# A change to a kernel

A Trainium2 kernel in raw Bass. Each change is traced through the code before it is run; then its result is given, and at the end why.

## The inputs

From the reference program:

~~~python
D_MODEL = 1024
BATCH = 1
SEQ = 256
DEPTH = 2
N_MIXERS = 4
F32 = jnp.float32
ROPE_THETA = 10000.0
DEEPNORM_ALPHA = (2.0 * DEPTH) ** 0.25
DEEPNORM_BETA = (8.0 * DEPTH) ** -0.25
LN_EPS = 1e-5
NEG_INF = -1e30
D_FF = ((8 * D_MODEL + 3 * 256 - 1) // (3 * 256)) * 256
RWKV_HEAD_DIM = 64
RWKV_HEADS = D_MODEL // RWKV_HEAD_DIM
RWKV_LORA_DECAY = 64
RWKV_LORA_ICLR = 64
RWKV_LORA_GATE = 128
RWKV_GN_EPS = 64e-5
GDN_HEAD_DIM = 128
GDN_HEADS = D_MODEL // GDN_HEAD_DIM
GDN_CONV = 4
GDN_CHUNK = 64
GDN_QKV = 3 * GDN_HEADS * GDN_HEAD_DIM
GDN_PROJ = 4 * GDN_HEADS * GDN_HEAD_DIM + 2 * GDN_HEADS
DIFF_HEADS = 8
DIFF_HEAD_DIM = D_MODEL // (2 * DIFF_HEADS)
ATTN_Q_BLOCK = 128
SWA_HEAD_DIM = 64
SWA_Q_HEADS = D_MODEL // SWA_HEAD_DIM
SWA_KV_HEADS = SWA_Q_HEADS // 8
SWA_WINDOW = 128
SWA_QKV = (SWA_Q_HEADS + 2 * SWA_KV_HEADS) * SWA_HEAD_DIM
N_META = 16
BLOCK = 128
SSD_HEADS = 8
SSD_HEAD_DIM = 64
SSD_D = SSD_HEADS * SSD_HEAD_DIM
SSD_GROUPS = 2
SSD_STATE = 64
def setup_inputs(seed=0):
    out = dict(first_inputs(seed))
    for name, value in second_inputs(seed + 1).items():
        if name != "x":
            out[name + "_2"] = value
    return out
def setup_inputs(seed=0):
    import zlib
    import numpy as np
    out = dict(_drawn_inputs(seed))
    spreads = {}
    factors = {'rwkv_w1': 8.0,
     'rwkv_w2': 8.0,
     'rwkv_a0': 5.752,
     'rwkv_k_k': 4.178,
     'rwkv_gn_g': 8.0,
     'rwkv_gn_b': 8.0,
     'gdn_norm_g': 8.0,
     'conv_b_2': 6.205,
     'd_skip_2': 8.0,
     'ssd_norm_g_2': 7.804,
     'fox_f_b_2': 27.984,
     'mla_q_norm_g_2': 8.0,
     'mla_kv_norm_g_2': 8.0}
    for name, (base, spread) in spreads.items():
        noise = np.random.default_rng([zlib.crc32(name.encode()), seed]).standard_normal(out[name].shape)
        drawn = base * np.exp(spread * noise) if base else spread * noise
        out[name] = jnp.asarray(drawn.astype(out[name].dtype))
    for name, factor in factors.items():
        out[name] = (out[name] * factor).astype(out[name].dtype)
    return out
~~~

## The kernel

This version passes the check below. Parts that the changes do not touch are left out, as marked.

~~~python
from contextlib import ExitStack
import numpy as np
import concourse.bass as bass
from concourse import mybir
ALU = mybir.AluOpType
ACT = mybir.ActivationFunctionType
F32 = mybir.dt.float32
F32R = mybir.dt.float32r
AX_X = mybir.AxisListType.X
P = 128
D = 1024
DT = D // P
SEQ = 256
META = 16
TALL = META + SEQ
# ... lines 16 to 20 left out
RING = 5
HIGHS = 3
# ... lines 23 to 26 left out
BANKS = 8
PIECES = [(0, 1), (0, 0)] + [(0, q) for q in range(2, 6)] + [(1, q) for q in range(6)]
FIRST = 2
PIECE_SLABS = 4
ADA_SLABS = len(PIECES) * PIECE_SLABS
# ... lines 32 to 90 left out
def low_by_vector_engine(q):
    n = max(i for i in range(len(STAGES)) if STAGE_AT[i] <= q)
    return STAGES[n] == "ffn" and HIGHS <= q - STAGE_AT[n] < HIGHS + FT
def param_columns():
    cols, at = {}, 0
    def add(name, n):
        nonlocal at
        cols[name] = at
        at += n
# ... lines 100 to 123 left out
    cols["_n"] = at
    return cols
def constants():
    parts, cols, at = [], {}, 0
    def add(name, a):
        nonlocal at
# ... lines 130 to 132 left out
        cols[name] = at
        at += a.shape[1]
# ... lines 135 to 157 left out
    add("half", np.stack([i < 64, i >= 64], 1))
# ... lines 159 to 165 left out
    cols["_n"] = at
    return cols, np.concatenate(parts, 1)
class Counts:
    def __init__(self):
        self.sent, self.taken, self.last = {}, {}, None
    def sig(self, sem):
        self.sent[sem] = self.sent.get(sem, 0) + 1
        self.last = (sem, self.sent[sem])
        return sem
    def nth(self, sem, n=1):
        self.taken[sem] = self.taken.get(sem, 0) + n
        return self.taken[sem]
def first_and_second_block(nc, stream, ada, params, consts, xin, cin, meta, out):
# ... lines 179 to 183 left out
    nv, na, ng = nc.vector, nc.scalar, nc.gpsimd
    with ExitStack() as ctx:
        def sb(name, shape):
            return ctx.enter_context(nc.sbuf_tensor(name, shape, F32))
        def sem(name):
            return ctx.enter_context(nc.semaphore(name))
        ring_at = -(-nc.sbuf_base // 32) * 32
        high_at = ring_at + 4 * RING * BLOCKS * P
        arena_at = high_at + 4 * HIGHS * BLOCKS * P
# ... lines 193 to 196 left out
        ring = over("ring", [P, RING, BLOCKS, P], F32, ring_at)
        ring_low = over("ring_low", [P, RING, BLOCKS, P], F32R, ring_at)
        high = over("high", [P, HIGHS, BLOCKS, P], F32R, high_at)
        ada_ring = over("ada_ring", [P, HIGHS, 2, D], F32, high_at)
# ... lines 201 to 207 left out
        cond = sb("cond", [P, DT])
        one = sb("one", [P, 1])
        acc = sb("acc", [P, 2, D])
# ... lines 211 to 214 left out
        silu_t = sb("silu_t", [P, 2, TALL])
# ... lines 216 to 224 left out
        bank = [ctx.enter_context(nc.psum_tensor(f"bank{b}", [P, 512], F32)) for b in range(BANKS)]
        slab_loaded = [sem(f"slab_loaded{s}") for s in range(RING)]
        slab_used = sem("slab_used")
        inputs_loaded, cond_loaded, consts_loaded = sem("inputs_loaded"), sem("cond_loaded"), sem("consts_loaded")
        ada_loaded = [sem(f"ada_loaded{n}") for n in range(HIGHS)]
        ada_used, first_piece, later_piece = sem("ada_used"), sem("first_piece"), sem("later_piece")
        piece_summed, ada_scaled = sem("piece_summed"), sem("ada_scaled")
        stored = sem("stored")
        high_ready = sem("weights_high_ready")
        low_by_gpsimd, low_by_vector = sem("weights_low_by_gpsimd"), sem("weights_low_by_vector")
        hidden_low = sem("hidden_low")
        input_low, meta_low, a2g = sem("input_low"), sem("meta_low"), sem("meta_high")
        output_ready = sem("output_ready")
        vstep, astep, pool_step = sem("vector_step"), sem("scalar_step"), sem("pool_step")
        full = {r: [sem(f"bank{b}_full_for_{r}") for b in range(BANKS)] for r in ("vector", "scalar")}
        full_for_vector, full_for_scalar = full["vector"], full["scalar"]
        free = {r: [sem(f"bank{b}_free_by_{r}") for b in range(BANKS)] for r in ("vector", "scalar")}
        cond_ready = sem("cond_ready")
        gate_full, silu_ready = sem("gate_full"), sem("silu_ready")
        up_full, hidden_ready = sem("up_full"), sem("hidden_ready")
        resid_ready = sem("resid_ready")
        centered, squared = sem("centered"), sem("squared")
        square_added, base_ready, sums_ready = sem("square_added"), sem("residual_base_ready"), sem("base_sums_ready")
        shift_ready, shift_squared = sem("shift_ready"), sem("shift_squared")
        var_ready, std_ready = sem("var_ready"), sem("std_ready")
        normed, input_high_ready = sem("normed"), sem("input_high_ready")
        lerp_ready, lerp_used = sem("lerp_ready"), sem("lerp_used")
# ... lines 252 to 257 stand in the diff
        def square_sums(T):
            return acc[:, 1, 0:T]
        def slot(i):
            return arena[:, i]
        def tl(i, j, T=SEQ, t0=0):
            return arena[:, i, j, t0:t0 + T]
        def pc(name, j=0, rows=P, width=1):
            return par[0:rows, PC[name] + j:PC[name] + j + width]
        def cm(name, w=P, off=0, rows=P, r0=0):
            return con[r0:rows, CC[name] + off:CC[name] + off + w]
        ident = cm("ident")
# ... lines 269 to 281 left out
        DS = flat(8, 1536, 2048).rearrange("p (n f) -> p n f", n=4)
        XD = flat(6, 0, 1536).rearrange("p (n f) -> p n f", n=3)
        FV = flat(5, 4 * TALL, 4 * TALL + 768).rearrange("p (n f) -> p n f", n=3)
        MV = flat(3, 4 * TALL, 4 * TALL + 768).rearrange("p (n f) -> p n f", n=3)
        CB = flat(9, 0, 864).rearrange("p (g f) -> p g f", g=2)
        PKT = XX[:, :, :, :].rearrange("p a b f -> p (a b f)")[:, 0:864].rearrange("p (n f) -> p n f", n=2)
        def prob(h):
            return arena[:, 2, 4:7] if h % 2 else prob_even
        def decay_col(i, h, sn):
            return TC[0:sn, i, 12 + h:13 + h]
# ... lines 292 to 297 stand in the diff
        def _(sp):
            slabs = -(-len(M) // BLOCKS)
            def ada_slab(a):
                if a >= HIGHS:
                    sp.wait_ge(ada_used, a - HIGHS + 1)
                sp.dma_start(ada_ring[:, a % HIGHS], ada[a]).then_inc(ada_loaded[a % HIGHS], 16)
            def slab(s):
                if s >= RING:
                    sp.wait_ge(slab_used, s - RING + 1)
                sp.dma_start(ring[:, s % RING], stream[s]).then_inc(slab_loaded[s % RING], 16)
            sp.dma_start(cond[:, :], cin).then_inc(cond_loaded, 16)
            for a in range(HIGHS):
                ada_slab(a)
            for dst, src in ((par[:, :], params), (arena[:, XAS, :, META:TALL], xin), (arena[:, US, :, 0:META], meta)):
                sp.dma_start(dst, src).then_inc(inputs_loaded, 16)
            for a in range(HIGHS, FIRST * PIECE_SLABS):
                ada_slab(a)
            slab(0)
            sp.dma_start(con[:, :], consts).then_inc(consts_loaded, 16)
            for s in range(1, RING):
# ... lines 318 to 326 stand in the diff
            for half in range(2):
                js = slice(4 * half, 4 * half + 4)
                sp.wait_ge(output_ready, 4 * half + 4)
                sp.dma_start(out[:, js], arena[:, US, js, META:TALL]).then_inc(stored, 16)
            sp.wait_ge(stored, 32)
        @block.tensor
        def _(eng):
            pe = Counts()
            prev = [None] * BANKS
            at, owed, given_back = [0], [], [0]
            def freed(b):
                r = prev[b] or "vector"
                n = pe.nth(free[r][b], 1 if prev[b] else 0)
                prev[b] = None
                return free[r][b], n
            def mm(o, l, r, start=True, stop_=True, hold=False):
                ins = nc.tensor.matmul(o, l, r, start=start, stop=stop_, skip_group_check=True)
                if owed and not hold:
                    ins.then_inc(owed.pop(0), 1)
                return ins
# ... lines 347 to 351 left out
            def closing(b, reader):
                prev[b] = reader
# ... lines 354 to 359 left out
            def w(key):
                while M[at[0]][0] == "pad":
                    at[0] += 1
                n = at[0]
                assert M[n] == key, (M[n], key)
                s = n // BLOCKS
                if n % BLOCKS == 0:
                    eng.wait_ge(slab_loaded[s % RING], 16 * (s // RING + 1))
                    left(s)
                at[0] += 1
                return ring[:, s % RING, n % BLOCKS, :]
            def split_block(key):
                while M[at[0]][0] == "pad":
                    at[0] += 1
                n = at[0]
# ... lines 375 to 384 left out
                at[0] += 1
                return high[:, q % HIGHS, n % BLOCKS, :], ring_low[:, s % RING, n % BLOCKS, :]
# ... lines 387 to 410 left out
            def project_by_parts(stage, name, layer, n_tiles, T, banks, reader, n0=0, freed_by=None):
                for n in range(n_tiles):
# ... lines 413 to 417 left out
                    prev[b] = freed_by or reader
            def project(name, layer, n_tiles, k_tiles, rhs, T, banks, reader, n0=0, ready=None, final=False, freed_by=None):
                for n in range(n_tiles):
                    b = banks[n % len(banks)]
                    eng.wait_ge(*freed(b))
                    for k in range(k_tiles):
                        if n == 0 and ready is not None:
                            eng.wait_ge(ready, pe.nth(ready))
# ... lines 426 to 429 left out
                    prev[b] = freed_by or reader
                if final:
                    prev[b] = None
# ... lines 433 to 470 left out
            def ffn(name_g, name_u, name_d, layer, T, up0):
# ... lines 472 to 500 left out
                left(at[0] // BLOCKS)
# ... lines 502 to 532 left out
                            if l < levels - 1:
                                mm(bank[2 + p][:, o:o + P], XX[:, u, 1], ZZ[:, u], True, True)
                            m = mm(bank[2 + p][:, o + P:o + 2 * P], ZZ[:, u], XX[:, u, 1], True, True, hold=u % 2)
                            if u % 2:
                                m.then_inc(told(2 + p, "vector"), 1)
            def sum_piece(n, b, ready):
                eng.wait_ge(ready, pe.nth(ready))
                eng.wait_ge(*freed(b))
                for f in range(DT):
                    m = mm(bank[b][:, f:f + 1], acc[:, n % 2, P * f:P * f + P], one[:, :], True, True, hold=f == 7)
# ... lines 543 to 550 stand in the diff
            project("rwkv_k", 0, 8, 8, L[0], SEQ, B4, "scalar", ready=lerp_ready)
            owed.append(lerp_used)
            eng.wait_ge(*freed(4))
            eng.wait_ge(*freed(5))
            for k in range(8):
                wk = w(("w1a1", 0, 0, k))
                eng.wait_ge(lerp_ready, pe.nth(lerp_ready))
                m = mm(bank[4][0:64, 0:SEQ], wk[:, 0:64], L[1](k), k == 0, k == 7, hold=k == 7)
                if k == 7:
                    m.then_inc(told(4, "scalar"), 1)
            owed.append(lerp_used)
            eng.wait_ge(lerp_ready, pe.nth(lerp_ready, 8))
            for k in range(8):
                wk = ring[:, ((at[0] - 8 + k) // BLOCKS) % RING, (at[0] - 8 + k) % BLOCKS, :]
# ... lines 565 to 576 left out
            project("rwkv_r", 0, 8, 8, L[1], SEQ, B4, "scalar", ready=lerp_ready)
            owed.append(lerp_used)
            project("rwkv_v", 0, 8, 8, L[0], SEQ, B4, "scalar", ready=lerp_ready)
            owed.append(lerp_used)
            project("g1", 0, 1, 8, L[1], SEQ, [4], "scalar", ready=lerp_ready, final=True)
            eng.wait_ge(a2p, pe.nth(a2p))
            project("g2", 0, 8, 1, lambda k: small[:, 1, 0:SEQ], SEQ, B4, "scalar", final=True)
            left(PROJ_SLABS)
            eng.wait_ge(consts_loaded, 16)
            eng.wait_ge(a2p, pe.nth(a2p))
            row_sums(9, 4, "vector", "hsel", 16)
            eng.wait_ge(v2p, pe.nth(v2p))
            row_sums(3, 5, "scalar", "hsel", 16)
            eng.wait_ge(v2p, pe.nth(v2p))
# ... lines 591 to 597 stand in the diff
                    ts = slice(P * tau, P * tau + P)
                    b = 4 + tau
                    eng.wait_ge(*freed(b))
                    for n, s in enumerate((8, 4, 6, 5)):
                        m = transpose_to(bank[b][:, P * n:P * n + P], arena[:, s, j, ts], hold=n == 3)
                        if n == 3:
                            m.then_inc(told(b, "scalar"), 1)
                for u in range(4):
                    tau, e = u // 2, u % 2
                    ts = slice(P * tau, P * tau + P)
                    b = 6 + e
                    eng.wait_ge(*freed(b))
                    rows = slice(64 * e, 64 * e + 64)
                    ra = arena[rows, 5:8:2, j, ts]
                    mm(bank[b][:, 0:256], arena[rows, 6, j, ts], ra, True, True)
                    mm(bank[b][:, 256:512], arena[rows, 4, j, ts], ra, True, True, hold=True).then_inc(closing(b, "vector"), 1)
                for p in range(2):
                    eng.wait_ge(v2p, pe.nth(v2p))
                    eng.wait_ge(*freed(2 + p))
                    for u in (2 * p, 2 * p + 1):
                        m = transpose_to(bank[2 + p][:, P * (u % 2):P * (u % 2) + P], XX[:, u, 1], hold=u % 2)
# ... lines 619 to 625 stand in the diff
                    b = 4 + tau
                    eng.wait_ge(*freed(b))
                    for e in range(2):
                        m = mm(bank[b][:, 64 * e:64 * e + 64], GM[:, 2 * tau + e, 256:384],
                               TOK[:, tau, 0, 64 * e:64 * e + 64], True, True, hold=e)
                        if e:
                            m.then_inc(told(b, "scalar"), 1)
                for tau in range(2):
                    eng.wait_ge(a2p, pe.nth(a2p))
                    b = 4 + tau
# ... lines 636 to 686 left out
                           tl(7, j)[:, 64 * c:64 * c + 64], True, True, hold=c == 3)
                    if c == 3:
                        m.then_inc(told(b, "vector"), 1)
            eng.wait_ge(v2p, pe.nth(v2p, 4))
            row_sums(5, 4, "scalar", "hsel", 16)
            eng.wait_ge(a2p, pe.nth(a2p))
            spread(small[0:16, 0, 0:SEQ], "hselT", 16, B4, told)
            eng.wait_ge(a2p, pe.nth(a2p))
            row_sums(3, 5, "vector", "hsel", 16)
            eng.wait_ge(v2p, pe.nth(v2p))
# ... lines 697 to 703 stand in the diff
            norm(SEQ)
            first_four("gdn", [("gdn_in", 0, n) for n in range(4)], SEQ, [told(b, "vector") for b in B4])
            prev[0:4] = ["scalar"] * 4
            eng.wait_ge(*freed(4))
            eng.wait_ge(*freed(5))
            w_high, w_low = split_block(("gdn_ba", 0, 0, 0))
            for k in range(8):
                c = slice(16 * k, 16 * k + 8)
                by_parts(bank[4][0:8, 0:SEQ], w_high[:, c], w_low[:, c], input_high("gdn", k, SEQ),
                         input_rest(k, SEQ), k == 0, k == 7, told(4, "scalar"))
# ... lines 714 to 719 left out
            left(-(-at[0] // BLOCKS))
# ... lines 721 to 821 left out
            QT = ((0, 128), (128, 128), (256, 16))
            def by_packed(o, lhs, rhs, hold):
                for i, (s0, sn) in enumerate(QT):
                    m = mm(o[:, s0:T], lhs(i, sn), rhs[0:sn, PK[i]:PK[i] + T - s0], i == 0, i == 2, hold=hold and i == 2)
                return m
            def mixer(l):
                first_four("mixer", [("mix_in", l, n) for n in range(4)], T, [told(b, "vector") for b in B4])
                prev[0:4] = ["scalar"] * 4
# ... lines 830 to 847 left out
                left(-(-at[0] // BLOCKS))
# ... lines 849 to 854 left out
                for i, (s0, sn) in enumerate(QT):
                    for n, row in enumerate((4, 5)):
                        o = 24 * i + 12 * n
                        m = transpose_to(bank[6][0:sn, o:o + 12], arena[0:12, 9, row, s0:s0 + sn], rows=12,
# ... lines 859 to 863 left out
                for i, (s0, sn) in enumerate(QT):
                    b = (2, 3, 6)[i]
                    eng.wait_ge(*freed(b))
                    for j in range(4):
                        m = transpose_to(bank[b][0:sn, P * j:P * j + P], tl(2, j, T)[:, s0:s0 + sn], hold=j == 3)
                        if j == 3:
                            m.then_inc(closing(b, "vector"), 1)
                for i, (s0, sn) in enumerate(QT):
                    b = (7, 0, 1)[i]
                    eng.wait_ge(*freed(b))
                    for n, (s, j) in enumerate(((4, 2), (4, 3), (5, 2), (5, 3))):
                        m = transpose_to(bank[b][0:sn, P * n:P * n + P], tl(s, j, T)[:, s0:s0 + sn], hold=n == 3)
                        if n == 3:
                            m.then_inc(closing(b, "scalar"), 1)
                for g in range(2):
                    for i, (s0, sn) in enumerate(QT):
# ... lines 880 to 882 left out
                        m = mm(bank[b][0:sn, o:o + T - s0], tl(8, 4 + g, T)[:, s0:s0 + sn],
                               tl(2, 5, T)[:, s0:T], True, True, hold=i != 1)
                        if i != 1:
                            m.then_inc(closing(b, "vector"), 1)
                def decays(h):
                    cum = arena[0:12, 9, 5]
                    for i, (s0, sn) in enumerate(QT):
# ... lines 890 to 892 left out
                        mm(bank[b][0:sn, o:o + T - s0], cm("sel12", sn, P * h, 12), cum[:, s0:T], True, False)
# ... lines 894 to 939 left out
                for h in range(8):
# ... lines 941 to 943 left out
                    for i, (q0, qn) in enumerate(QT):
                        for kb in range(i + 1):
                            k0, kn = QT[kb]
                            b, o = ((4, q0), (5, q0 - P), (5, 144))[kb]
                            m = transpose_to(bank[b][0:kn, o:o + qn], prob(h)[0:qn, i, k0:k0 + kn], rows=qn,
# ... lines 949 to 975 left out
        def _(eng):
            a = Counts()
            act = na.activation
            def norm(T, highs=()):
                act(cols[0:1, 61:62], one[0:1, :], ACT.Sqrt).then_inc(a.sig(astep), 1)
                for j in range(7):
# ... lines 982 to 984 left out
                    to = bank[1 + j % 2][:, 0:T] if j else square_sums(T)
                    act(to, tl(9, j, T), ACT.Square).then_inc(a.sig(squared), 1)
                    if j >= 5 and highs:
                        weights_high(highs[j - 5])
                a.nth(square_added, 2)
                eng.wait_ge(centered, a.nth(centered))
                act(tl(9, 7, T), tl(9, 7, T), ACT.Square).then_inc(a.sig(squared), 1)
                eng.wait_ge(shift_ready, a.nth(shift_ready))
                act(small[:, 0, 0:T], small[:, 0, 0:T], ACT.Square).then_inc(a.sig(shift_squared), 1)
                eng.wait_ge(var_ready, a.nth(var_ready))
                act(small[:, 1, 0:T], small[:, 1, 0:T], ACT.Sqrt).then_inc(a.sig(std_ready), 1)
            def weights_high(q):
                s = HL[q]
                eng.wait_ge(slab_loaded[s % RING], 16 * (s // RING + 1))
# ... lines 999 to 1014 stand in the diff
                    eng.wait_ge(normed, a.nth(normed))
                    if n < len(STAGES):
                        act(input_high(STAGES[n], j, T), tl(9, j, T), ACT.Identity, bias=lnc[:, n, 1, j:j + 1],
                            scale=lnc[:, n, 0, j:j + 1]).then_inc(a.sig(signal), 1)
                        continue
                    act(tl(US, j, T, t0), tl(9, j, T), ACT.Identity, bias=lnc[:, n, 1, j:j + 1],
                             scale=lnc[:, n, 0, j:j + 1]).then_inc(a.sig(signal), 1)
            def ffn(n, T):
                q0 = STAGE_AT[n]
                weights_high(q0 + 2)
                weights_high(q0 + 3)
                for f in range(FT):
# ... lines 1027 to 1029 left out
                    act(silu_t[:, f % 2, 0:T], bank[2 * (f % 3)][:, 0:T], ACT.Silu).then_inc(a.sig(silu_ready), 1)
# ... lines 1031 to 1039 left out
            def copies(n_tiles, banks, dst, func=ACT.Copy, T=SEQ, last=None, **kw):
# ... lines 1041 to 1045 left out
            act(cond[:, :], cond[:, :], ACT.Silu).then_inc(a.sig(cond_ready), 1)
# ... lines 1047 to 1049 left out
            eng.wait_ge(full_for_scalar[4], a.nth(full_for_scalar[4]))
            act(small[0:64, 0, 0:SEQ], bank[4][0:64, 0:SEQ], ACT.Tanh).then_inc(a.sig(a2p), 1)
            eng.wait_ge(full_for_scalar[5], a.nth(full_for_scalar[5]))
            act(small[64:128, 0, 0:SEQ], bank[5][64:128, 0:SEQ], ACT.Copy).then_inc(a.sig(a2p), 1)
            for n in range(8):
                for half, dst in ((0, 5), (1, 6)):
                    b = 2 * (n % 2) + half
                    eng.wait_ge(full_for_scalar[b], a.nth(full_for_scalar[b]))
                    act(tl(dst, n), bank[b][:, 0:SEQ], ACT.Sigmoid, bias=pc("a0" if half else "w0", n)).then_inc(a.sig(free["scalar"][b]), 1)
            for n in range(8):
# ... lines 1060 to 1066 stand in the diff
            copies(8, B4, lambda n: tl(US, n, SEQ, META), last=a2v)
            eng.wait_ge(consts_loaded, 16)
            eng.wait_ge(v2a, a.nth(v2a))
            act(slot(9)[:, :, 0:SEQ], slot(2)[:, :, 0:SEQ], ACT.Square).then_inc(a.sig(a2p), 1)
            eng.wait_ge(v2a, a.nth(v2a))
            act(small[0:16, 2, 0:SEQ], small[0:16, 2, 0:SEQ], ACT.Sqrt).then_inc(a.sig(a2v), 1)
            eng.wait_ge(full_for_scalar[5], a.nth(full_for_scalar[5]))
            act(small[0:16, 1, 0:SEQ], bank[5][0:16, 0:SEQ], ACT.Copy).then_inc(a.sig(free["scalar"][5]), 1)
            eng.wait_ge(v2a, a.nth(v2a))
            act(slot(3)[:, :, 0:SEQ], slot(9)[:, :, 0:SEQ], ACT.Exp, scale=-DECAY_SCALE).then_inc(a.sig(a2v), 1)
            eng.wait_ge(v2a, a.nth(v2a))
# ... lines 1078 to 1091 stand in the diff
                    act(AZ[:, tau, :, 64:128], bank[b][:, 0:P].rearrange("p (n f) -> p n f", n=2), ACT.Copy).then_inc(a.sig(a2p), 1)
                for tau in range(2):
# ... lines 1094 to 1107 stand in the diff
            ffn(0, SEQ)
            norm(SEQ, next_highs(1)), norm_out(1, SEQ)
            weights_high(STAGE_AT[1] + 2)
            rows8 = lambda n, T=SEQ, r=8: arena[0:r, 9, n, 0:T]
            eng.wait_ge(v2a, a.nth(v2a))
            def soft(r, T, alog):
                act(rows8(2, T, r), rows8(1, T, r), ACT.Abs).then_inc(a.sig(astep), 1)
                eng.wait_ge(*a.last)
                act(cols[0:r, 48:49], pc(alog, rows=r), ACT.Exp).then_inc(a.sig(astep), 1)
                act(rows8(2, T, r), rows8(2, T, r), ACT.Exp, scale=-1.0).then_inc(a.sig(a2v), 1)
            for n in range(24):
                b = n % 4
                if n == 3:
                    eng.wait_ge(full_for_scalar[4], a.nth(full_for_scalar[4]))
                    act(rows8(0), bank[4][0:8, 0:SEQ], ACT.Sigmoid).then_inc(a.sig(astep), 1)
                    eng.wait_ge(full_for_scalar[5], a.nth(full_for_scalar[5]))
                    act(rows8(1), bank[5][0:8, 0:SEQ], ACT.Identity, bias=pc("gdn_dtb", rows=8)).then_inc(a.sig(astep), 1)
# ... lines 1125 to 1128 left out
                if n % 2 == 0:
                    weights_high(STAGE_AT[1] + HIGHS + n // 2)
            eng.wait_ge(*a.last)
            act(slot(8)[:, :, 0:SEQ], slot(2)[:, :, 0:SEQ], ACT.Square).then_inc(a.sig(astep), 1)
            act(slot(3)[:, :, 0:SEQ], slot(4)[:, :, 0:SEQ], ACT.Square).then_inc(a.sig(a2p), 1)
            for n in range(24, 32):
# ... lines 1135 to 1137 left out
                if n % 2 == 0 and HIGHS + n // 2 < STAGE_SLABS["gdn"]:
                    weights_high(STAGE_AT[1] + HIGHS + n // 2)
            eng.wait_ge(v2a, a.nth(v2a))
            act(small[0:8, 2, 0:SEQ], small[0:8, 2, 0:SEQ], ACT.Sqrt).then_inc(a.sig(astep), 1)
            act(small[0:8, 1, 0:SEQ], small[0:8, 1, 0:SEQ], ACT.Sqrt).then_inc(a.sig(a2v), 1)
            act(rows8(5, P), rows8(4, P), ACT.Exp, scale=-1.0, bias=rows8(4)[:, P - 1:P]).then_inc(a.sig(a2p), 1)
            for hp in range(4):
# ... lines 1145 to 1147 left out
                for u in range(4):
                    c, h = u % 2, 2 * hp + u // 2
                    act(DC[:, u], bank[6][:, P * u:P * u + P], ACT.Exp, bias=cols[:, 16 + 8 * c + h:17 + 8 * c + h]).then_inc(a.sig(a2p if u == 3 else astep), 1)
                for hh in range(2):
# ... lines 1152 to 1154 left out
                    for n, col in enumerate((h, 8 + h, 32 + h)):
                        act(TOK[:, hh, n], bank[b][:, P * n:P * n + P], ACT.Copy, scale=cols[:, col:col + 1]).then_inc(a.sig(a2p if hh and n == 2 else a2v if not hh and n == 0 else astep), 1)
                both = lambda b: bank[b][:, 0:2 * P].rearrange("p (n f) -> p n f", n=2)
                eng.wait_ge(full_for_scalar[4], a.nth(full_for_scalar[4]))
                act(AZ[:, :, 0], both(4), ACT.Copy).then_inc(a.sig(a2p), 1)
                eng.wait_ge(full_for_scalar[5], a.nth(full_for_scalar[5]))
                act(ZZ[:, 0:4:2], both(5), ACT.Copy).then_inc(a.sig(a2p), 1)
                eng.wait_ge(full_for_scalar[7], a.nth(full_for_scalar[7]))
                act(ZZ[:, 1:4:2], both(7), ACT.Copy).then_inc(a.sig(a2p), 1)
                eng.wait_ge(full_for_scalar[4], a.nth(full_for_scalar[4]))
                act(arena[:, 7, 2 * hp:2 * hp + 2, 0:SEQ], bank[4][:, :].rearrange("p (n f) -> p n f", n=2), ACT.Copy).then_inc(a.sig(free["scalar"][4]), 1)
# ... lines 1166 to 1172 left out
            act(input_parts["ffn"][:, :, 0:META], arena[:, US, :, 0:META], ACT.Copy).then_inc(a.sig(a2g), 1)
            norm(SEQ, next_highs(3)), norm_out(3, SEQ)
            T = TALL
            QT = ((0, 128), (128, 128), (256, 16))
            def mixer(l):
                weights_high(STAGE_AT[4 + 3 * l] + 2)
                eng.wait_ge(v2a, a.nth(v2a))
                for n in range(6):
                    b = n % 4
                    if n == 3:
                        eng.wait_ge(full_for_scalar[4], a.nth(full_for_scalar[4]))
                        act(rows8(1, T, 12), bank[4][0:12, 0:T], ACT.Identity, bias=cols[0:12, 50:51], scale=cm("sign12", 1, 0, 12)).then_inc(a.sig(astep), 1)
# ... lines 1185 to 1188 left out
                    if n % 2 == 0:
                        weights_high(STAGE_AT[4 + 3 * l] + HIGHS + n // 2)
                for n in range(13):
# ... lines 1192 to 1196 left out
                    elif n < 6:
                        for e in range(2):
                            act(tl(7, 2 * (n - 4) + e, T), src, ACT.Copy, scale=cm("half_fox", 1, e)).then_inc(a.sig(free["scalar"][b] if e else astep), 1)
                    elif n < 10:
                        act(tl(4, n - 6, T), src, ACT.Copy).then_inc(a.sig(free["scalar"][b]), 1)
                    else:
                        act(tl(4, n - 6, T), src, ACT.Copy).then_inc(a.sig(free["scalar"][b]), 1)
                    if n % 2 == 0 and HIGHS + (n + 6) // 2 < STAGE_SLABS["mixer"]:
                        weights_high(STAGE_AT[4 + 3 * l] + HIGHS + (n + 6) // 2)
# ... lines 1206 to 1209 left out
                for n in range(2):
                    eng.wait_ge(full_for_scalar[n], a.nth(full_for_scalar[n]))
                    for e in range(2):
                        act(tl(7, 4 + 2 * n + e, T), bank[n][:, 0:T], ACT.Copy, scale=cm("half_mla", 1, e)).then_inc(a.sig(free["scalar"][n] if e else astep), 1)
                for n in range(4):
                    b = (0, 1, 4, 5)[n]
                    eng.wait_ge(full_for_scalar[b], a.nth(full_for_scalar[b]))
                    act(tl(5, n, T), bank[b][:, 0:T], ACT.Copy).then_inc(a.sig(free["scalar"][b] if n < 3 else a2p), 1)
                for i, (s0, sn) in enumerate(QT):
                    b = (7, 0, 1)[i]
                    eng.wait_ge(full_for_scalar[b], a.nth(full_for_scalar[b]))
                    act(FV[0:sn, i], bank[b][0:sn, 0:256], ACT.Copy).then_inc(a.sig(astep), 1)
                    act(MV[0:sn, i], bank[b][0:sn, 256:512], ACT.Copy).then_inc(a.sig(free["scalar"][b]), 1)
                for h in range(8):
                    for i, (s0, sn) in enumerate(QT):
# ... lines 1225 to 1227 left out
                        act(PKT[0:sn, h % 2, PK[i]:PK[i] + T - s0], bank[b][0:sn, o:o + T - s0], ACT.Exp,
                                 bias=cols[0:sn, 24 * i + 12 + h - 0:24 * i + 13 + h] if 0 else decay_col(i, h, sn)).then_inc(a.sig(a2v if i == 2 else astep), 1)
# ... lines 1230 to 1233 left out
                def turned(h):
                    eng.wait_ge(full_for_scalar[5], a.nth(full_for_scalar[5]))
                    for i, (s0, sn) in enumerate(QT):
                        b, o = ((4, 0), (5, 0), (5, 144))[i]
                        act(PKT[0:sn, h % 2, PK[i]:PK[i] + T - s0], bank[b][0:sn, o:o + T - s0], ACT.Copy).then_inc(a.sig(a2p if i == 2 else astep), 1)
                    if h % 2:
                        b = 6 + h // 2 % 2
                        eng.wait_ge(full_for_scalar[b], a.nth(full_for_scalar[b]))
                        act(tl(US, 4 + h // 2, T), bank[b][:, 0:T], ACT.Copy).then_inc(a.sig(free["scalar"][b]), 1)
# ... lines 1243 to 1261 left out
        def _(eng):
# ... lines 1263 to 1265 left out
            def residual(T, coef=None, scale=1.0):
# ... lines 1267 to 1277 left out
                for j in range(DT):
                    b = 6 + j % 2
                    by = coef(j) if coef else scale
# ... lines 1281 to 1300 left out
                    if j >= 4:
                        eng.wait_ge(resid_ready, v.sent[resid_ready])
# ... lines 1303 to 1358 left out
            def weights_low(q):
                eng.wait_ge(high_ready, q + 1)
                nv.tensor_tensor(ring_low[:, HL[q] % RING], ring[:, HL[q] % RING], high[:, q % HIGHS].bitcast(F32),
                                 ALU.subtract).then_inc(low_by_vector, 1)
            def ffn(n, T):
                q0 = STAGE_AT[n]
                weights_low(q0 + HIGHS)
                for f in range(FT):
# ... lines 1367 to 1369 left out
                    nv.tensor_tensor(tl(6 + f // DT, f % DT, T), silu_t[:, f % 2, 0:T], up, ALU.mult).then_inc(v.sig(vstep), 1)
                    nv.tensor_tensor(hidden_high(f, T), silu_t[:, f % 2, 0:T], up, ALU.mult).then_inc(v.sig(hidden_ready), 1)
                    if f < FT - 1:
                        weights_low(q0 + HIGHS + 1 + f)
# ... lines 1374 to 1385 left out
            def modulation(n, b):
                i, q = PIECES[n]
                at = slice(8 * q, 8 * q + 8)
                eng.wait_ge(piece_summed, n + 1)
                nv.tensor_tensor(mods[:, i, at], bank[b][:, 0:DT], pc(f"ada_b{i}", 8 * q, width=DT), ALU.add).then_inc(v.sig(free["vector"][b]), 1)
                eng.wait_ge(*v.last)
                nv.tensor_scalar(mod1[:, i, at], mods[:, i, at], 1.0, None, ALU.add).then_inc(v.sig(vstep), 1)
# ... lines 1393 to 1398 left out
            for n in range(FIRST):
                for k in range(DT):
                    a = PIECE_SLABS * n + k // 2
                    w_k = ada_ring[:, a % HIGHS, k % 2]
                    if k % 2 == 0:
                        eng.wait_ge(ada_loaded[a % HIGHS], 16 * (a // HIGHS + 1))
                    if k == 0:
                        nv.tensor_scalar(acc[:, n], w_k, cond[:, 0:1], None, ALU.mult).then_inc(v.sig(vstep), 1)
                    else:
                        eng.wait_ge(*v.last)
                        nv.scalar_tensor_tensor(out=acc[:, n], in0=w_k, scalar=cond[:, k:k + 1], in1=acc[:, n],
# ... lines 1410 to 1415 stand in the diff
                nv.tensor_scalar(lnc[:, n, 2], g, ALPHA, None, ALU.mult).then_inc(v.sig(vstep), 1)
                nv.tensor_scalar(lnc[:, n, 3], b, ALPHA, None, ALU.mult).then_inc(v.sig(vstep), 1)
                if n > 2:
                    nv.tensor_copy(lnc[:, n, 0], g).then_inc(v.sig(vstep), 1)
                    nv.tensor_copy(lnc[:, n, 1], b).then_inc(v.sig(vstep), 1)
            for n in range(FIRST):
                modulation(n, n)
            eng.wait_ge(*v.last)
            for j in range(DT):
                nv.tensor_scalar(tl(US, j, SEQ, META), tl(XAS, j, SEQ, META), mod1[:, 0, 8 + j:9 + j],
# ... lines 1426 to 1490 left out
            for j in range(DT):
                if j == 0:
                    modulation(FIRST, 0)
# ... lines 1494 to 1508 left out
                modulation(FIRST + 1 + j, 0)
# ... lines 1510 to 1528 left out
            for n, l, q in ((0, 0, 3), (1, 1, 0), (2, 1, 3)):
                g, b = gain_and_bias(n)
                shift, scale = mods[:, l, 8 * q:8 * q + 8], mod1[:, l, 8 * q + 8:8 * q + 16]
                nv.tensor_tensor(lnc[:, n, 0], g, scale, ALU.mult).then_inc(v.sig(vstep), 1)
                nv.tensor_tensor(lnc[:, n, 1], b, scale, ALU.mult).then_inc(v.sig(vstep), 1)
# ... lines 1534 to 1579 left out
            modulation(len(PIECES) - 1, 0)
# ... lines 1581 to 1685 left out
            QT = ((0, 128), (128, 128), (256, 16))
            def mixer(l):
# ... lines 1688 to 1727 left out
                for g in range(2):
                    nv.tensor_scalar(tl(8, 4 + g, T), tl(2, 4, T), cm("half", 1, g), None, ALU.mult).then_inc(v.sig(vstep), 1)
# ... lines 1730 to 1733 left out
                for i, (s0, sn) in enumerate(QT):
# ... lines 1735 to 1737 left out
                for i, (s0, sn) in enumerate(QT):
# ... lines 1739 to 1743 left out
                for g in range(2):
                    for i, (s0, sn) in enumerate(QT):
# ... lines 1746 to 1748 left out
                        nv.tensor_copy(CB[0:sn, g, PK[i]:PK[i] + T - s0], bank[b][0:sn, o:o + T - s0]).then_inc(v.sig(free["vector"][b] if i != 1 else vstep), 1)
                eng.wait_ge(*v.last)
                for h in range(8):
                    eng.wait_ge(a2v, v.nth(a2v))
                    for i, (s0, sn) in enumerate(QT):
                        x = PKT[0:sn, h % 2, PK[i]:PK[i] + T - s0]
                        nv.tensor_tensor(x, x, CB[0:sn, h // 4, PK[i]:PK[i] + T - s0], ALU.mult).then_inc(v.sig(v2p if i == 2 else vstep), 1)
# ... lines 1756 to 1792 left out
                nv.tensor_tensor(tl(US, j, T), tl(US, j, T), tl(3, j, T), ALU.mult).then_inc(v.sig(v2a if j == 3 else vstep), 1)
            for l in range(DEPTH):
                ffn(3 + 3 * l, T)
                residual(T, scale=0.5)
                norm(4 + 3 * l, T)
                mixer(l)
                residual(T)
                norm(5 + 3 * l, T)
                ffn(5 + 3 * l, T)
                residual(T, scale=0.5)
                norm(6 + 3 * l, T)
# ... lines 1804 to 1810 stand in the diff
                eng.wait_ge(high_ready, q + 1)
                rest(ring_low[:, HL[q] % RING], ring[:, HL[q] % RING], high[:, q % HIGHS].bitcast(F32), low_by_gpsimd)
            def base_sums(T):
                t0 = xview(T)
                eng.wait_ge(base_ready, g.nth(base_ready))
                for half, js in ((0, (1, 2, 3)), (1, (5, 6))):
                    s_ = x_sums(half, T)
                    for j in js:
                        if j > 4 * half + 1:
                            eng.wait_ge(*g.last)
                        first = tl(XAS, 4 * half, T, t0) if j == 4 * half + 1 else s_
                        ng.tensor_tensor(s_, first, tl(XAS, j, T, t0), ALU.add).then_inc(g.sig(sums_ready if j == 6 else pool_step), 1)
            def stage(n, T, Tn):
                q0 = STAGE_AT[n]
                weights_low(q0)
                weights_low(q0 + 1)
                eng.wait_ge(input_low, g.nth(input_low, DT))
                weights_low(q0 + 2)
                base_sums(T)
                if STAGES[n] == "ffn":
                    for f in range(FT):
                        eng.wait_ge(hidden_ready, g.nth(hidden_ready))
                        rest(hidden_rest(f, T), tl(6 + f // DT, f % DT, T), hidden_high(f, T).bitcast(F32), hidden_low)
# ... lines 1834 to 1851 stand in the diff
                if n == 3:
                    eng.wait_ge(a2g, 1)
                    rest(input_parts["low"][:, :, 0:META], arena[:, US, :, 0:META],
                         input_parts["ffn"][:, :, 0:META].bitcast(F32), meta_low)
                stage(n, SEQ if n < 3 else TALL, SEQ if n < 4 else TALL)
def _pack_stream(x):
    def padded(a, rows=P, width=P):
        full = np.zeros((rows, width), np.float32)
        full[: a.shape[0], : a.shape[1]] = a
        return full
# ... lines 1862 to 1894 left out
    for at, (name, layer, n, k) in enumerate(m):
        if name == "pad":
            continue
        out[at // BLOCKS, :, at % BLOCKS] = dense[name, layer][P * k:P * k + P, P * n:P * n + P]
    return out
def _pack_ada(x):
    out = np.empty((ADA_SLABS, P, 2, D), np.float32)
    for n, (i, q) in enumerate(PIECES):
        piece = x["ada_w"][i][:, D * q:D * q + D].reshape(PIECE_SLABS, 2, P, D)
        out[PIECE_SLABS * n:PIECE_SLABS * (n + 1)] = piece.transpose(0, 2, 1, 3)
# ... lines 1905 to 1960 left out
~~~

## The check

Each version is built for the chip and then run in the instruction-level simulator with its race detector on. The run must end, and the outputs must be finite and agree with the reference within bounds. A version can fail by a data race, a semaphore race, a deadlock, NaN or inf, wrong values, a read of memory that it has not written, or a refusal by the build. The simulator fills memory that was never written with NaN and refuses most reads of bytes that still belong to an earlier tile.

## Change 1, to the kernel above

~~~diff
--- before.py
+++ after.py
@@ -252,6 +252,7 @@
         v2p, a2p = sem("vector_result_for_tensor"), sem("scalar_result_for_tensor")
         v2a, a2v = sem("vector_result_for_scalar"), sem("scalar_result_for_vector")
         p2v = sem("tensor_done_for_vector")
+        conds_ready, piece_half = sem("spread_cond_ready"), sem("piece_half_full")
         XAS, US = 0, 1
         def x_sums(half, T):
             return acc[:, 0, TALL * half:TALL * half + T]
@@ -292,6 +293,7 @@
         GM = arena[:, 3].rearrange("p j t -> p (j t)")[:, 0:2048].rearrange("p (u f) -> p u f", u=4)
         def xview(T):
             return TALL - T
+        CONDS = silu_t.rearrange("p a t -> p (a t)")[:, 0:32 * DT].rearrange("p (k m) -> p k m", k=DT)
         norm_of = {"mixer": 0, "ffn": 1}
         block = ctx.enter_context(nc.Block())
         @block.sync
@@ -318,9 +320,9 @@
                 slab(s)
             for s in range(RING, PROJ_SLABS + RING):
                 slab(s)
-                if s - RING < FIRST * PIECE_SLABS:
+                if s - RING < HIGHS:
                     ada_slab(FIRST * PIECE_SLABS + s - RING)
-            for a in range(2 * FIRST * PIECE_SLABS, ADA_SLABS):
+            for a in range(FIRST * PIECE_SLABS + HIGHS, ADA_SLABS):
                 ada_slab(a)
             for s in range(PROJ_SLABS + RING, slabs):
                 slab(s)
@@ -543,8 +545,27 @@
                     if f == 7:
                         m.then_inc(piece_summed, 1)
                 prev[b] = "vector"
+            def weighted_piece(n, ready):
+                for h in range(2):
+                    eng.wait_ge(*freed(h))
+                for k0 in range(0, DT, 4):
+                    for k in range(k0, k0 + 4, 2):
+                        a = PIECE_SLABS * n + k // 2
+                        eng.wait_ge(ada_loaded[a % HIGHS], 16 * (a // HIGHS + 1))
+                    for h in range(2):
+                        for k in range(k0, k0 + 4):
+                            a, q = PIECE_SLABS * n + k // 2, 32 * (k - k0)
+                            m = mm(bank[h][q:q + 32, 0:512], CONDS[:, k], ada_ring[:, a % HIGHS, k % 2, 512 * h:512 * h + 512],
+                                   k0 == 0, k0 > 0, hold=(h, k - k0) in ((0, 3), (1, 1), (1, 3)))
+                            if h and k - k0 in (1, 3):
+                                m.then_inc(ada_used, 1)
+                            elif k - k0 == 3:
+                                m.then_inc(piece_half, 1)
+                prev[0] = prev[1] = None
+                sum_piece(n, 0, ready)
             for n in range(FIRST):
                 sum_piece(n, n, first_piece)
+            eng.wait_ge(conds_ready, 1)
             U = lambda k: tl(US, k, SEQ, META)
             L = [lambda k: tl(2, k), lambda k: tl(3, k)]
             B4 = [0, 1, 2, 3]
@@ -591,7 +612,7 @@
             spread(small[0:16, 2, 0:SEQ], "hselT", 16, B4)
             for j in range(DT):
                 if j == 0:
-                    sum_piece(FIRST, 0, later_piece)
+                    weighted_piece(FIRST, later_piece)
                 if j == 0:
                     eng.wait_ge(v2p, pe.nth(v2p))
                 for tau in range(2):
@@ -619,7 +640,7 @@
                         if u % 2:
                             m.then_inc(told(2 + p, "vector"), 1)
                 inverse(6)
-                sum_piece(FIRST + 1 + j, 0, later_piece)
+                weighted_piece(FIRST + 1 + j, later_piece)
                 eng.wait_ge(a2p, pe.nth(a2p, 2))
                 eng.wait_ge(v2p, pe.nth(v2p, 2))
                 for tau in range(2):
@@ -697,7 +718,7 @@
             spread(small[0:16, 2, 0:SEQ], "hselT", 16, B4)
             spread(small[0:16, 1, 0:SEQ], "hselT", 16, B4)
             eng.wait_ge(v2p, pe.nth(v2p))
-            sum_piece(len(PIECES) - 1, 0, later_piece)
+            weighted_piece(len(PIECES) - 1, later_piece)
             out_projection("rwkv_out", 0, 8, lambda k: tl(5, k), SEQ)
             norm(SEQ)
             ffn("ffn_in", "ffn_in", "ffn_out", 0, SEQ, FT)
@@ -999,16 +1020,12 @@
                 if q >= HIGHS:
                     eng.wait_ge(slab_used, HL[q - HIGHS] + 1)
                 act(high[:, q % HIGHS], ring[:, s % RING], ACT.Copy).then_inc(a.sig(high_ready), 1)
-            def scaled(a_slab):
-                at = a_slab % HIGHS
-                eng.wait_ge(ada_loaded[at], 16 * (a_slab // HIGHS + 1))
-                for half in range(2):
-                    k = 2 * (a_slab % PIECE_SLABS) + half
-                    piece = a_slab // PIECE_SLABS
-                    to = ada_ring[:, at, half] if k else acc[:, piece % 2]
-                    if k == 0:
-                        eng.wait_ge(piece_summed, piece - 1)
-                    act(to, ada_ring[:, at, half], ACT.Copy, scale=cond[:, k:k + 1]).then_inc(a.sig(ada_scaled), 1)
+            def piece_sums(n):
+                for h in range(2):
+                    eng.wait_ge(piece_half, a.nth(piece_half))
+                    if h:
+                        eng.wait_ge(ada_used, PIECE_SLABS * (n + 1))
+                    act(acc[:, n % 2, 512 * h:512 * h + 512], bank[h][:, :], ACT.Copy).then_inc(a.sig(later_piece if h else astep), 1)
             def norm_out(n, T, signal=input_high_ready):
                 t0 = xview(T)
                 for j in range(DT):
@@ -1060,7 +1077,6 @@
                 b = B4[n % 4]
                 eng.wait_ge(full_for_scalar[b], a.nth(full_for_scalar[b]))
                 act(tl(7, n), bank[b][:, 0:SEQ], ACT.Copy).then_inc(a.sig(free["scalar"][b]), 1)
-                scaled(FIRST * PIECE_SLABS + n)
             copies(8, B4, lambda n: tl(8, n))
             eng.wait_ge(full_for_scalar[4], a.nth(full_for_scalar[4]))
             act(small[:, 1, 0:SEQ], bank[4][:, 0:SEQ], ACT.Sigmoid).then_inc(a.sig(a2p), 1)
@@ -1078,14 +1094,14 @@
             act(slot(5)[:, :, 0:SEQ], slot(5)[:, :, 0:SEQ], ACT.Exp, scale=-DECAY_SCALE).then_inc(a.sig(a2v), 1)
             act(slot(9)[:, :, 0:SEQ], slot(9)[:, :, 0:SEQ], ACT.Exp, scale=DECAY_SCALE).then_inc(a.sig(a2v), 1)
             for j in range(DT):
-                s0 = (2 * FIRST + j) * PIECE_SLABS
+                if j == 0:
+                    piece_sums(FIRST)
                 for tau in range(2):
                     b = 4 + tau
                     eng.wait_ge(full_for_scalar[b], a.nth(full_for_scalar[b]))
                     act(TOK[:, tau], bank[b][:, 0:384].rearrange("p (n f) -> p n f", n=3), ACT.Copy).then_inc(a.sig(astep), 1)
                     act(AZ[:, tau, :, 0:64], bank[b][:, 384:512].rearrange("p (n f) -> p n f", n=2), ACT.Copy).then_inc(a.sig(a2p), 1)
-                scaled(s0)
-                scaled(s0 + 1)
+                piece_sums(FIRST + 1 + j)
                 for tau in range(2):
                     b = 4 + tau
                     eng.wait_ge(full_for_scalar[b], a.nth(full_for_scalar[b]))
@@ -1094,14 +1110,13 @@
                     b = 4 + tau
                     eng.wait_ge(full_for_scalar[b], a.nth(full_for_scalar[b]))
                     act(PP[:, 2 * tau:2 * tau + 2], bank[b][:, 0:256].rearrange("p (n f) -> p n f", n=2), ACT.Copy).then_inc(a.sig(a2p), 1)
-                scaled(s0 + 2)
-                scaled(s0 + 3)
             eng.wait_ge(full_for_scalar[4], a.nth(full_for_scalar[4]))
             act(small[0:16, 0, 0:SEQ], bank[4][0:16, 0:SEQ], ACT.Copy, scale=1.0 / 64).then_inc(a.sig(a2p), 1)
             eng.wait_ge(v2a, a.nth(v2a, 4))
             act(slot(3)[:, :, 0:SEQ], slot(5)[:, :, 0:SEQ], ACT.Square).then_inc(a.sig(a2p), 1)
             eng.wait_ge(v2a, a.nth(v2a))
             act(small[0:16, 2, 0:SEQ], small[0:16, 2, 0:SEQ], ACT.Sqrt).then_inc(a.sig(a2v), 1)
+            piece_sums(len(PIECES) - 1)
             eng.wait_ge(ada_used, ADA_SLABS)
             first_highs(0)
             norm(SEQ), norm_out(0, SEQ)
@@ -1410,6 +1425,9 @@
                                                 op0=ALU.mult, op1=ALU.add).then_inc(v.sig(ada_used if k % 2 else vstep), 1)
                 eng.wait_ge(*v.last)
                 nv.tensor_copy(acc[:, n, 0:1], acc[:, n, 0:1]).then_inc(v.sig(first_piece), 1)
+            nv.memset(silu_t[:, 0], 0.0).then_inc(v.sig(vstep), 1)
+            eng.wait_ge(*v.last)
+            nv.tensor_copy(CONDS[:, :, 0], cond[:, :]).then_inc(v.sig(conds_ready), 1)
             eng.wait_ge(inputs_loaded, 48)
             for n in range(10):
                 g, b = gain_and_bias(n)
@@ -1804,7 +1822,6 @@
         @block.gpsimd
         def _(eng):
             g = Counts()
-            g.sent[ada_used] = FIRST * PIECE_SLABS
             def rest(out, whole, part, signal):
                 ng.tensor_tensor(out, whole, part, ALU.subtract).then_inc(signal, 1)
             def weights_low(q):
@@ -1834,18 +1851,6 @@
                 for q in range(q0 + HIGHS, STAGE_AT[n + 1]):
                     if not low_by_vector_engine(q):
                         weights_low(q)
-            eng.wait_ge(ada_used, FIRST * PIECE_SLABS)
-            for n in range(FIRST, len(PIECES)):
-                for k in range(DT):
-                    a = PIECE_SLABS * n + k // 2
-                    w_k = ada_ring[:, a % HIGHS, k % 2]
-                    eng.wait_ge(ada_scaled, g.nth(ada_scaled))
-                    if k:
-                        if k > 1:
-                            eng.wait_ge(*g.last)
-                        ng.tensor_tensor(acc[:, n % 2], acc[:, n % 2], w_k, ALU.add).then_inc(g.sig(ada_used if k % 2 else pool_step), 1)
-                eng.wait_ge(*g.last)
-                ng.tensor_copy(acc[:, n % 2, 0:1], acc[:, n % 2, 0:1]).then_inc(later_piece, 1)
             eng.wait_ge(piece_summed, len(PIECES) - 1)
             base_sums(SEQ)
             for n in range(len(STAGES)):
~~~

### Trace

1. The hunks in order:
 - Semaphores: adds `conds_ready` and `piece_half`.
 - View: adds `CONDS` over `silu_t`, shape [128, 8, 32].
 - Sync queue: three ada slabs (8, 9, 10) now go between ring slabs, and 11 to 47 follow after.
 - Tensor: adds `weighted_piece` on banks 0 and 1, with `ada_used` and `piece_half`, then `sum_piece(n, 0, ...)`. Adds a wait on `conds_ready`.
 - Tensor: three call sites change from `sum_piece` to `weighted_piece`.
 - Scalar: `scaled` is replaced by `piece_sums`, copying banks 0 and 1 into `acc[:, n % 2]` and signalling `later_piece`. Its calls move.
 - Vector: zeroes `silu_t[:, 0]`, then fills column 0 of each `CONDS` block.
 - Gpsimd: the weighted accumulation and its counter seed are removed.

2. Bounds and values of `CONDS`. The flattened `silu_t` has 2 × 272 = 544 columns, and the view takes 32 × 8 = 256. `nv.memset(silu_t[:, 0], 0.0)` covers 272 columns, so all 256 are written. `eng.wait_ge(*v.last)` separates memset from copy, and the copy signals `conds_ready`, for which the tensor engine waits before its first `weighted_piece`. The stationary block is [cond_k, 0 × 31]. Whether `silu_t`, a tensor handle, has `rearrange` directly cannot be settled from the printed code.

3. Shapes of the matmuls. Stationary is [128, 32], moving is [128, 512], output is `bank[h][q:q + 32, 0:512]` with q = 0, 32, 64, 96. That is 512 fp32, one full 2 KiB bank row, and the start partitions are legal column tiles. Does `start` on four matmuls in one bank clear each other's bits? The Trainium skill's PSUM page gives the zero region as bank × written quadrants, so q = 0 and q = 32 do not touch each other. At k0 = 4 the matmuls use start False and add: quadrant 0 gets k = 0 and 4, quadrant 1 gets k = 1 and 5, and so on. Row q holds the partial sum and 31 rows hold zero. `sum_piece` then sums over all 128 partitions with `one`, which gives the intended total.

4. `ada_used` count. The vector engine sends 8 in the first two pieces. In each weighted piece, h = 1 with k − k0 in (1, 3) sends 2 for k0 = 0 and 2 for k0 = 4, so 4 per piece. For n = 2 the values run 9, 10, 11, 12. The h = 0 pass over all four k comes before h = 1, and matmuls complete in program order, so value 9 means slab 8 has been read by both halves. The tensor increments come after `first_piece` waits, hence after the vector ones. Totals reach 8 + 40 = 48 = `ADA_SLABS`.

5. Slab supply. `ada_slab(8)` waits for 6, `ada_slab(10)` for 8: both come from the vector engine. `ada_slab(11)` waits for 9, sent at the first k0 = 0 pass. That pass needs slabs 8 and 9 only, already asked for. Slab 12 waits for 10. The second pass needs 10 and 11, and nothing there depends on later ring slabs. The ring slabs issued before slab 11 run to index `PROJ_SLABS + RING - 1`, whose requirement is `slab_used` ≥ PROJ_SLABS. `left(PROJ_SLABS)` stands before the weighted pieces. No cycle shows.

6. `piece_half` count, run by hand for n = 2. The increment is `elif k - k0 == 3: m.then_inc(piece_half, 1)`, reached only for h = 0. It lies inside `for k0 in range(0, DT, 4)`, so it fires twice:
 - k0 = 0, h = 0, k = 3: `piece_half` becomes 1. Bank 0 holds only k = 0..3.
 - k0 = 0, h = 1, k = 0..3: bank 1 first half, `ada_used` 9, 10.
 - k0 = 4, h = 0, k = 4..7: bank 0 is written again, `piece_half` becomes 2 after k = 7.
 - k0 = 4, h = 1: bank 1 second half, `ada_used` 11, 12.

7. Which value does the reader ask for? In `piece_sums`, `eng.wait_ge(piece_half, a.nth(piece_half))` stands inside `for h in range(2)`, and `nth` advances by one. For piece 2, h = 0 waits for 1 and h = 1 waits for 2. The extra wait `ada_used >= 12` applies only `if h`. So the copy `act(acc[:, 0, 0:512], bank[0][:, :], ACT.Copy)` is released at value 1, when bank 0 still lacks k = 4..7.

8. Could another line hold the scalar engine back until 2? For n = 2, `piece_sums(FIRST)` is the first act in the j loop. Its preceding waits are on `v2a` and earlier banks. The printed signals that the second pass gives are `piece_half` 2 and `ada_used` 11 and 12, none awaited before the h = 0 copy. Could the tensor engine instead be held until the copy is done? Between k = 3 and k = 4 of h = 0 it waits only on `ada_loaded` for slabs 10 and 11. Slab 11 waits on `ada_used` ≥ 9, a tensor signal. So neither side is ordered: the scalar read of all of bank 0 and the tensor writes to all four quadrants of bank 0 can overlap.

9. A middle piece and the last. Piece 6 is the fifth weighted piece: increments 9 and 10 come from it, h = 0 waits for 9, which is again the k0 = 0 pass. Piece 11 is the tenth: h = 0 waits for 19 of 20. The counts stay in step across pieces, so there is no hang, and the same opening recurs in all ten. If the copy came early enough, `acc` would hold only half of the k terms for columns 0 to 511, finite but wrong.

10. The h = 1 copy. It waits for `piece_half` 2 and `ada_used` 12, so bank 1 is complete. It signals `later_piece`, on which `sum_piece` waits before writing bank 0, and the scalar queue runs in order. Reuse of banks 0 and 1 by the next piece is behind that same wait.

11. Removed gpsimd work. `ada_scaled` has no remaining user printed. `base_sums(SEQ)` still waits `piece_summed` ≥ 11. Piece 11 uses `acc[:, 1]` and `x_sums` uses `acc[:, 0]`, so these stay apart. `silu_t` is next written by the scalar engine in `ffn(0, SEQ)`, after `piece_sums(11)` has waited for the final matmul through `ada_used`; this one closes.

12. Weighing. Steps 6 to 8 leave a PSUM read in the scalar engine with no ordering against later accumulating matmuls on the same bank and quadrants. The missing order is structural on every schedule, and the early copy could also yield wrong values, but the race detector meets the conflict first. The unseen question about `rearrange` is a lesser risk. The forecast is a data race on bank 0 in the first weighted piece.

Verdict before the run: it fails with a data race (chance of passing: 4 in 100).

### Result

The version failed with a data race.

~~~text
PsumBankConflict: PSUM bank conflict (core 0): PE WRITE(bank0) and the earlier Activation READ(bank0) both use PSUM bank 0, partitions 0-31, and nothing orders them: the earlier instruction is Activation instruction #59 and engine PE is only synchronized with Activation instructions through #54.
Prior Instruction I-17048 : ACT Activation wait:S[piece_half_full]>=1 out=[dt.float32@acc_set:[[2048, 128], [1, 512]]] in=[dt.float32@bank0_set:[[512, 128], [1, 512]], 0, 1, 0] func=ActivationFunctionType.Copy  update:S[scalar_step]++1
Current Instruction I-1118 :  PE Matmult wait:S[ada_loaded2]>=64 out=[dt.float32@bank0_set:[[512, 32], [1, 512]]] in=[dt.float32@ada_ring_52_set+2048:[[6144, 128], [1, 512]], dt.float32@silu_t_set+128:[[544, 128], [1, 32]]] start_tensor_calc=False stop_tensor_calc=True tile_size=(128, 32) tile_position=(0, 0) 
~~~

## Trying a fix

Steps 6 to 8 found this fault: the Activation copy behind `S[piece_half_full]>=1` reads bank0 unordered with the PE matmul at `silu_t_set+128`, which is k = 4. The repair has to release the first copy only after both bank 0 passes, two counts per piece.

~~~diff
--- before.py
+++ after.py
@@ -1023,7 +1023,8 @@
             def piece_sums(n):
                 for h in range(2):
-                    eng.wait_ge(piece_half, a.nth(piece_half))
                     if h:
                         eng.wait_ge(ada_used, PIECE_SLABS * (n + 1))
+                    else:
+                        eng.wait_ge(piece_half, a.nth(piece_half, 2))
                     act(acc[:, n % 2, 512 * h:512 * h + 512], bank[h][:, :], ACT.Copy).then_inc(a.sig(later_piece if h else astep), 1)
             def norm_out(n, T, signal=input_high_ready):
~~~

The bank 0 copy now waits for 2, 4, up to 20, each sent by the k = 7 matmul of h = 0, so only bank 1 is written beside it. The bank 1 copy waits for `ada_used` 12, 16, up to 48, sent by its last matmul. The next writes of either bank follow `later_piece`. Totals stay matched and no wait asks for more than is sent. The remaining risk is a second fault in the left-out lines that the first one hid. Chance of passing: 87 in 100.

The patched version passed the check.

The run confirms that the copy of bank 0 and the later matmuls are ordered and that the outputs agree; the patched version was not run on a chip. The patch cures the fault and keeps the change whole. The bank 0 copy may still overlap the second pass over bank 1. Sending `piece_half` from the k = 7 matmul alone would be another place to mend, if the reader then took one count per piece; with the waits of change 1, the h = 1 wait of the first weighted piece would ask for 2 and only 1 would be sent. In the patched version the k = 3 increment releases nothing by itself.

## Why change 1 failed

The message states the rule that decides the case: two engines may not use one PSUM bank and the same partitions with nothing ordering them. The Trainium skill's PSUM page says that such an overlap on one bank and quadrant raises `PSUM_COLLISION` and spoils reads. Before the change the weighted terms were added in SBUF, by the gpsimd engine, behind `ada_scaled` and `ada_used`, so these pieces had no copy of a partial sum out of PSUM. A run on a chip could go wrong too: even without an overlap, an early copy takes only half of the terms for columns 0 to 511 (not run).

The trace in hindsight. The forecast before the run was right, and steps 6 to 8 decided it. The message bears out the first weighted piece. Recounted, the values hold: waits for 9 and 19 in pieces 6 and 11, `ada_used` 9 to 12 and then 48, ten weighted pieces. Step 2's doubt about `rearrange` is settled: the kernel was built and ran. The patched version passed, so no second fault was hidden behind the first. The half sum of step 9 was not run.

To carry over. When an accumulation into a bank is split into passes, count how often the "bank full" increment fires per piece, and check that a reader of the full sum waits for something that comes no earlier than the last matmul into that bank.
